# Layer norm, recurrent and convolution mixers, projection and routed expert layer

A Trainium2 kernel in raw Bass, and a series of changes to it. Each change is traced through the code, then its result is given.

The kernel normalises 256 rows of width 2048, projects them in 16 column chunks, runs a gated linear recurrence and a gated 31-tap convolution, and projects the result back in 8 output chunks. A second norm, a router, 16 expert pairs with overflow items and a third norm follow. The sync engine streams weights through `raw_slot` and then through a ring of 8 slots that reuse the mixers' memory. The tensor engine multiplies into PSUM banks, the scalar and vector engines empty them, and GpSimd computes low-order weight parts and some row work. Each engine has its own block, and every order between engines is a counted semaphore such as `w_used`, `out_taken`, `norm_ready` or `arrived`.

## The inputs

The reference program's inputs, by name, type and shape:

~~~text
x: float32 [1, 256, 2048]
ln_in_g: float32 [2048]
ln_in_b: float32 [2048]
w_in: float32 [1, 2048, 4096]
lru_conv_w: float32 [1, 4, 1024]
lru_conv_b: float32 [1, 1024]
lru_w_a: float32 [1, 16, 64, 64]
lru_b_a: float32 [1, 1024]
lru_w_x: float32 [1, 16, 64, 64]
lru_b_x: float32 [1, 1024]
lru_lambda: float32 [1, 1024]
conf_conv_w: float32 [1, 31, 1024]
conf_conv_b: float32 [1, 1024]
conf_ln_g: float32 [1, 1024]
conf_ln_b: float32 [1, 1024]
w_out: float32 [1, 2048, 2048]
ln1_g: float32 [1, 2048]
ln1_b: float32 [1, 2048]
router_group_w: float32 [1, 2048, 4]
router_group_b: float32 [1, 4]
router_expert_w: float32 [1, 2048, 32]
router_expert_b: float32 [1, 32]
exp_w_gate: float32 [1, 4, 8, 2048, 512]
exp_w_up: float32 [1, 4, 8, 2048, 512]
exp_w_down: float32 [1, 4, 8, 512, 2048]
ln2_g: float32 [1, 2048]
ln2_b: float32 [1, 2048]
~~~

## The kernel

This version passes the check below. Parts that the changes do not touch are left out, as marked.

~~~python
from contextlib import ExitStack
import concourse.bass as bass
from concourse import mybir
D = 2048
SEQ = 256
P = 128
TT = SEQ // P
KD = D // P
HALF = D // 2
CT = HALF // P
LRU_TAPS = 4
CONF_TAPS = 31
HEAD = 64
GROUPS = 4
PER_GROUP = 8
EXPERTS = GROUPS * PER_GROUP
F = D // 4
SLOTS = 64
BLOCKS = SEQ // SLOTS
ITEMS = (2 * SEQ - 1) // (SLOTS + 1)
ALPHA = 2.0 ** 0.25
EPS = 1e-5
LRU_C = 8.0
RING = 8
SLOT = 4096
MIX_SLOTS = 4
RAW = 2
PART = SLOT // 2
CHUNK = SLOT // KD
PAIRS = HALF // CHUNK
OUT_CHUNKS = D // CHUNK
GU_PIECES = 4
DOWN_PIECES = 2
KP = KD // GU_PIECES
PAIR = 2 * (GU_PIECES + DOWN_PIECES)
UNROLL = 2
BODY = UNROLL * PAIR
TURNS = BODY // RING
NPAIRS = EXPERTS // 2
LOOPS = NPAIRS // UNROLL
QUARTERS = 4
ROUNDS = 8
END_BANKS = (3, 0, 2)
ITEM_PIECES = GU_PIECES + DOWN_PIECES
VEC_COLS = 896
LAST_SLOT = 6
N_G0, N_B0, N_G1, N_B1 = (i * KD for i in range(4))
ROWS_N = 4 * KD
R_LCW = 0
R_LCB = R_LCW + LRU_TAPS * CT
R_BA, R_BX, R_LAM = R_LCB + CT, R_LCB + 2 * CT, R_LCB + 3 * CT
R_CCB, R_CLG, R_CLB = R_LCB + 4 * CT, R_LCB + 5 * CT, R_LCB + 6 * CT
ROWS_A = R_LCB + 7 * CT
R_CCW = ROWS_A
TAP_ROWS = CONF_TAPS * CT
IN_ORDER = [("value", 0), ("gate", 0), ("value", 1), ("gate", 1), ("x", 0), ("g", 0), ("value", 2), ("gate", 2),
            ("value", 3), ("gate", 3), ("x", 1), ("g", 1), ("x", 2), ("x", 3), ("g", 2), ("g", 3)]
QUARTER_OF = {"x": 0, "g": 1, "value": 2, "gate": 3}
def build(nc, io, out):
# ... lines 60 to 62 left out
    ALU = mybir.AluOpType
    ACT = mybir.ActivationFunctionType
    AX = mybir.AxisListType
    ctx = ExitStack()
    with ctx:
        def sb(name, shape, dt=f32):
            return ctx.enter_context(nc.sbuf_tensor(name, shape, dt))
        def sem(name):
            return ctx.enter_context(nc.semaphore(name))
        with ExitStack() as mixers:
            def early(name, shape, dt=f32):
                return mixers.enter_context(nc.sbuf_tensor(name, shape, dt))
# ... lines 75 to 108 left out
        psum = ctx.enter_context(nc.psum_tensor("psum", [P, 8, 512], f32))
# ... lines 110 to 182 left out
        hi_act = sem("hi_act")
        hi_vec = sem("hi_vec")
        h_lo_ready = sem("h_lo_ready")
        w_hi_ready = sem("w_hi_ready")
        w_lo_ready = sem("w_lo_ready")
        w_used = sem("w_used")
        tile_done = sem("tile_done")
        mix_hi = sem("mix_hi")
        mix_lo = sem("mix_lo")
        conf_sig_ready = sem("conf_sig_ready")
        glu_ready = sem("glu_ready")
        conv_ready = sem("conv_ready")
        mean_ready = sem("mean_ready")
# ... lines 196 to 270 left out
        def chunk_no(q, i):
            return IN_ORDER.index((q, i))
        def chunk_bank(q, i):
            return psum[:, chunk_no(q, i) % 4, :].rearrange("p (a b) -> p a b", a=2)
        def bank_part(f):
            return slice(None), slice(4 * (f % 4), 4 * (f % 4) + 4), slice(f // 4 * P, (f // 4 + 1) * P)
        def raw_part(j):
            slot, b = raw_slot[j // 2 % RAW], j % 2
            return slot[:, :, b * P:(b + 1) * P] if j < 2 * len(IN_ORDER) else slot[:, b * CT:(b + 1) * CT, :]
        def split_part(w, j):
            return w[:, j % 2, :].rearrange("p (k c) -> p k c", k=KD if j < 2 * len(IN_ORDER) else CT)
        def gather_bank(n, q):
            return 4 + q if isinstance(n, int) and n == 0 else 0
        block = ctx.enter_context(nc.Block())
        @block.sync
        def _(sp):
            for t in range(TT):
                sp.dma_start(rows[:, t, :], x_v[t]).then_inc(x_here[t], 16)
            def load_chunk(i, src):
                if i >= RAW:
                    sp.wait_ge(w_lo_ready, 2 * (i - RAW) + 2)
                sp.dma_start(raw_slot[i % RAW], src).then_inc(chunk_here[i % RAW], 16)
            for i, c in enumerate(in_cols):
                if i == 1:
                    sp.wait_ge(params_here, 16 * 10)
                load_chunk(i, w_in_v[:, :, c:c + CHUNK])
            def load_gu(s, q, expert, w):
                src = (w_gate_v, w_up_v)[w]
                sp.dma_start(gu_slot[s][:, w], src[bass.ds(expert, 1), q].rearrange("o p k f -> (o p) k f")).then_inc(arrived[s], 16)
            early_halves = [(s, w) for s in range(MIX_SLOTS, RING) for w in range(2)]
            for n in range(OUT_CHUNKS):
                load_chunk(len(in_cols) + n, w_out_v[:, :, n * CHUNK:(n + 1) * CHUNK])
                if n == 2:
                    sp.wait_ge(lru_done, PAIRS)
                    sp.wait_ge(conf_done, 1)
                if n >= 2:
                    for _ in range(1 if n < OUT_CHUNKS - 1 else len(early_halves)):
                        s, w = early_halves.pop(0)
                        load_gu(s, s - MIX_SLOTS, 1, w)
            def load(s, q, expert, down):
                if not down:
                    for w in range(2):
                        load_gu(s, q, expert, w)
                else:
                    for c in range(2):
                        sp.dma_start(down_slot[s][:, c], w_down_v[bass.ds(expert, 1), q, c].rearrange(
                            "o p d -> (o p) d")).then_inc(arrived[s], 16)
            def await_piece(n, j):
                pair, q = n + j // PAIR, j % PAIR
                if q < 2 * GU_PIECES:
                    sp.wait_ge(gu_used, pair * 2 * GU_PIECES + q + 1)
                elif q < 2 * GU_PIECES + 2:
                    sp.wait_ge(down_used, pair + 1)
                else:
                    sp.wait_ge(y_done, pair * 4 + 4)
            def load_body(g):
                for j in range(BODY):
                    s = j % RING
                    if isinstance(g, int) and g == 0 and j < RAW:
                        sp.wait_ge(w_lo_ready, 2 * (len(in_cols) + OUT_CHUNKS - RAW + s) + 2)
                    elif isinstance(g, int) and g == 0 and j < MIX_SLOTS:
                        sp.wait_ge(w_used, 2 * (len(in_cols) + OUT_CHUNKS))
                    elif isinstance(g, int) and g == 0 and j < RING:
                        continue
                    else:
                        await_piece(g * UNROLL, j - RING)
                    first, q = 2 * (g * UNROLL + j // PAIR), j % PAIR
                    if q < 2 * GU_PIECES:
                        load(s, q % GU_PIECES, first + q // GU_PIECES, False)
                    else:
# ... lines 341 to 344 left out
            def load_item(i):
                expert = sp.value_load(items[0:1, 1, bass.ds(i, 1)], min_val=0, max_val=EXPERTS - 1)
                for q in range(ITEM_PIECES):
                    if isinstance(i, int):
                        await_piece((LOOPS - 1) * UNROLL, BODY - RING + q)
                    elif q == 0:
                        sp.wait_ge(i_down, i)
                    load(q, q % GU_PIECES, expert, q >= GU_PIECES)
            sp.wait_ge(items_ready, 1)
            n_items = sp.value_load(items[0:1, 0, 0:1], min_val=0, max_val=ITEMS)
            with sp.If(n_items > 0):
                load_item(0)
            await_piece((LOOPS - 1) * UNROLL, BODY - RING + LAST_SLOT)
            sp.dma_start(gain2, io["ln2_g"][0].partition_broadcast(P)).then_inc(gain_here[2], 16)
            sp.dma_start(shift2, io["ln2_b"][0].partition_broadcast(P)).then_inc(gain_here[2], 16)
            with sp.If(n_items > 1):
                with sp.Fori(1, ITEMS) as i:
                    with sp.If(n_items > i):
                        load_item(i)
            for t, cols, part, n in ((0, slice(0, D), out_part, 1), (1, slice(0, VEC_COLS), out_part, 2),
                                     (1, slice(VEC_COLS, D), pool_part, 1)):
                sp.wait_ge(part, n)
                sp.dma_start(out_v[t][:, cols], total[:, t, cols]).then_inc(stored, 16)
            sp.wait_ge(stored, 16 * 3)
        @block.gpsimd
        def _(pool):
            nc.gpsimd.memset(ident[:, :], 0.0)
            nc.gpsimd.memset(before[:, :], 1.0).then_inc(zeroed, 1)
            pool.wait_ge(zeroed, 1)
            nc.gpsimd.affine_select(out=ident[:, :], in_=ident[:, :], compare_op=ALU.not_equal, fill=1.0,
                                    base=0, pattern=[[-1, P]], channel_multiplier=1)
            nc.gpsimd.affine_select(out=before[:, :], in_=before[:, :], compare_op=ALU.is_gt, fill=0.0,
                                    base=0, pattern=[[1, P]], channel_multiplier=-1)
            nc.gpsimd.memset(eps[:, :], EPS).then_inc(consts, 1)
            nc.gpsimd.memset(w_a, 0.0)
            nc.gpsimd.memset(w_x, 0.0).then_inc(zeroed, 1)
            pool.dma_start(gain0, io["ln_in_g"].partition_broadcast(P)).then_inc(gain_here[0], 16)
            pool.dma_start(shift0, io["ln_in_b"].partition_broadcast(P)).then_inc(gain_here[0], 16)
            pool.dma_start(router_w[:, :, 0:GROUPS], io["router_group_w"].rearrange("l (k p) g -> (l p) k g", p=P)).then_inc(gates_here, 16)
            pool.dma_start(router_w[:, :, GROUPS:], io["router_expert_w"].rearrange("l (k p) g -> (l p) k g", p=P)).then_inc(gates_here, 16)
            pool.dma_start(router_b[:, 0:GROUPS], io["router_group_b"][0].partition_broadcast(P)).then_inc(gates_here, 16)
            pool.dma_start(router_b[:, GROUPS:], io["router_expert_b"][0].partition_broadcast(P)).then_inc(gates_here, 16)
            pool.wait_ge(zeroed, 2)
            for dst, name in ((w_a, "lru_w_a"), (w_x, "lru_w_x")):
                for b in range(2):
                    src = io[name].rearrange("l (c b) i j -> (l b) i c j", b=2)[b]
                    pool.dma_start(dst[b * HEAD:(b + 1) * HEAD, :, b * HEAD:(b + 1) * HEAD], src).then_inc(gates_here, 16)
            nc.gpsimd.memset(glu[:, :, :, 0:CONF_TAPS - 1], 0.0)
            nc.gpsimd.memset(lru_in[:, :, :, 0:LRU_TAPS - 1], 0.0)
            nc.gpsimd.memset(ones[:, :], 1.0)
            nc.gpsimd.memset(mean_w[:, :], 1.0 / HALF)
            nc.gpsimd.iota(slot_id[:, :, :], pattern=[[1, SEQ]], base=1, channel_multiplier=0,
                           allow_small_or_imprecise_dtypes=True)
            nc.gpsimd.iota(item_no[:, :], pattern=[[1, ITEMS + 1]], base=1, channel_multiplier=0,
                           allow_small_or_imprecise_dtypes=True)
            nc.gpsimd.iota(flag_val[:, 0, :], pattern=[[1, EXPERTS], [0, 3]], base=0, channel_multiplier=0,
                           allow_small_or_imprecise_dtypes=True)
            nc.gpsimd.iota(flag_val[:, 1, :], pattern=[[0, EXPERTS], [1, 3]], base=1, channel_multiplier=0,
# ... lines 403 to 405 left out
            def lower_w(j):
                pool.wait_ge(w_hi_ready, j + 1)
                nc.gpsimd.tensor_tensor(split_part(w_lo, j), raw_part(j), split_part(w_hi, j), ALU.subtract).then_inc(w_lo_ready, 1)
            lower_w(0)
            for f in range(0, 4 * TT, 2):
                pool.wait_ge(hi_act, f // 2 + 1)
                part = bank_part(f)
                ins = nc.gpsimd.tensor_tensor(part_lo[part], h_in_t[part], part_hi[part], ALU.subtract)
            ins.then_inc(h_lo_ready, 1)
            for j in range(1, 2 * (len(IN_ORDER) + OUT_CHUNKS)):
                lower_w(j)
                if j == 2 * len(IN_ORDER) + 3:
                    pool.wait_ge(mix_lo, 2)
                    pool.dma_start(gain1, io["ln1_g"][0].partition_broadcast(P)).then_inc(gain_here[1], 16)
                    pool.dma_start(shift1, io["ln1_b"][0].partition_broadcast(P)).then_inc(gain_here[1], 16)
            pool.wait_ge(gain_here[1], 32)
            for t in range(TT):
                pool.wait_ge(norm_ready, TT + t + 1)
                pool.wait_ge(h2_turned, 4 * (t + 1))
                nc.gpsimd.tensor_tensor(rows[:, t, :], rows[:, t, :], gain1, ALU.mult).then_inc(h2_gained, 1)
            pool.wait_ge(h2_gained, TT)
            nc.gpsimd.tensor_tensor(rows[:, TT - 1, :], rows[:, TT - 1, :], shift1, ALU.add).then_inc(h2_ready, 1)
            for t in range(TT):
                pool.wait_ge(h2_ready, TT)
                ins = nc.gpsimd.tensor_scalar(out=total[:, t, :], in0=rows[:, t, :], scalar1=ALPHA, scalar2=0.0,
                                              op0=ALU.mult, op1=ALU.add)
            ins.then_inc(total_ready, 1)
            rest = total[:, TT - 1, VEC_COLS:]
            pool.wait_ge(gain_here[2], 32)
            pool.wait_ge(last_scaled, 1)
            nc.gpsimd.tensor_tensor(rest, rest, gain2[:, VEC_COLS:], ALU.mult).then_inc(pool_gained, 1)
            pool.wait_ge(pool_gained, 1)
            nc.gpsimd.tensor_tensor(rest, rest, shift2[:, VEC_COLS:], ALU.add).then_inc(pool_part, 1)
        @block.scalar
        def _(act):
            def load_rows(dst, name, r, n, done):
                src = io[name]
                src = src.rearrange("(c q) -> c q", q=P) if len(src.shape) == 1 else (
                    src.rearrange("l (c q) -> (l c) q", q=P) if len(src.shape) == 2 else
                    src.rearrange("l k (c q) -> (l k c) q", q=P))
                act.dma_start(dst[r:r + n, :], src).then_inc(done, 16)
            for name, r in (("ln_in_g", N_G0), ("ln_in_b", N_B0), ("ln1_g", N_G1), ("ln1_b", N_B1)):
                load_rows(raw_n, name, r, KD, norm_here)
# ... lines 449 to 456 left out
            for t in range(TT):
                act.wait_ge(var_ready, t + 1)
                nc.scalar.activation(rstd[:, t:t + 1], moments[:, t, 1:2], ACT.Sqrt, bias=eps[:, 0:1]).then_inc(root_ready, 1)
            def upper_w(j):
                if j % 2 == 0:
                    i = j // 2
                    act.wait_ge(chunk_here[i % RAW], 16 * (i // RAW + 1))
                if j >= 2:
                    act.wait_ge(w_used, j - 1)
                nc.scalar.copy(split_part(w_hi, j), raw_part(j)).then_inc(w_hi_ready, 1)
            act.wait_ge(norm_turned, 1)
            nc.scalar.copy(norm_p[:, :], psum[:, 3, 0:ROWS_N]).then_inc(norm_p_ready, 1)
            act.wait_ge(norm_p_ready, 1)
            def even_banks(dst, turned_sem, done, g, b, split=False):
                for f in range(0, 4 * TT, 2):
                    act.wait_ge(turned_sem, f + 1)
# ... lines 473 to 490 left out
            def conf_gate(i):
                act.wait_ge(w_used, 2 * chunk_no("gate", i) + 2)
                if i >= 2:
                    act.wait_ge(glu_ready, i - 1)
                nc.scalar.activation(conf_sig[:, i % 2], chunk_bank("gate", i), ACT.Sigmoid).then_inc(conf_sig_ready, 1)
            def lru_take(i):
                act.wait_ge(w_used, 2 * chunk_no("x", i) + 2)
                if i >= 2:
                    act.wait_ge(a_in_ready, i - 1)
                nc.scalar.copy(lru_in[:, i % 2, :, LRU_TAPS - 1:], chunk_bank("x", i)).then_inc(lru_in_ready, 1)
            def lru_gelu(i):
                act.wait_ge(w_used, 2 * chunk_no("g", i) + 2)
                if i >= 2:
                    act.wait_ge(lru_done, i - 1)
                nc.scalar.activation(gelu[:, i % 2], chunk_bank("g", i), ACT.Gelu_apprx_tanh).then_inc(gelu_ready, 1)
# ... lines 506 to 524 left out
            def lru_root(i):
                act.wait_ge(gap_ready, i + 1)
                nc.scalar.activation(a_th, a_sq, ACT.Sqrt).then_inc(scale_ready, 1)
            def conf_square(_):
                act.wait_ge(centred, 1)
                nc.scalar.activation(square, conv, ACT.Square).then_inc(square_ready, 1)
            def conf_deviation(_):
                act.wait_ge(cvar_ready, 1)
                nc.scalar.activation(conf_rstd, psum[:, 7, 0:SEQ], ACT.Sqrt, bias=eps[:, 0:1]).then_inc(conf_root, 1)
            behind = {5: [(conf_gate, 0)], 9: [(conf_gate, 1)], 11: [(lru_take, 0)], 13: [(lru_gelu, 0)],
                      17: [(conf_gate, 2)], 18: [(lru_decays, 0)], 21: [(conf_gate, 3)],
# ... lines 536 to 548 left out
            for c in range(CT):
                ins = nc.scalar.activation(mix_t[:, CT + c, :], conv[:, c], ACT.Silu, bias=chan[:, R_CLB + c:R_CLB + c + 1],
                                           scale=chan[:, R_CLG + c:R_CLG + c + 1])
            ins.then_inc(conf_done, 1)
            for j in range(first_out + 1, first_out + 2 * OUT_CHUNKS):
                upper_w(j)
            for t in range(TT):
                act.wait_ge(var_ready, TT + t + 1)
                nc.scalar.activation(rstd[:, t:t + 1], moments[:, t, 1:2], ACT.Sqrt, bias=eps[:, 0:1]).then_inc(root_ready, 1)
            even_banks(h_t, h2_turned, h2t_act, N_G1, N_B1)
            act.wait_ge(logits_t, 1)
            for t in range(TT):
                at = slice(t * SLOTS, t * SLOTS + GROUPS + EXPERTS)
                ins = nc.scalar.copy(router_t[at, :], psum[at, t, 0:P])
            ins.then_inc(logits_copied, 1)
            act.wait_ge(exps_in, 1)
            nc.scalar.activation(rt[:, 480:490], rt[:, 470:480], ACT.Exp).then_inc(exps_ready, 1)
            nc.scalar.activation(sig[:, 0:1], eps[:, :], ACT.Silu)
            def take_quarter(n, q):
                act.wait_ge(xg_gathered, n * QUARTERS + q + 1)
                bank = gather_bank(n, q)
                nc.scalar.copy(xg[:, q * 4:(q + 1) * 4, :], psum[:, bank, :].rearrange(
                    "p (k s) -> p k s", k=4)).then_inc(xg_copied, 1)
            def take_place(n, parity):
                act.wait_ge(place_turned, n + 1)
                nc.scalar.copy(place[:, parity, :], psum[:, 2, 0:SEQ]).then_inc(place_copied, 1)
            def silu(n, e):
                act.wait_ge(gu_used, (n * 2 + e + 1) * GU_PIECES)
                nc.scalar.activation(sig, psum[:, 1, 0:F // 2], ACT.Silu).then_inc(silu_done, 1)
            def take_hid(n, e):
                act.wait_ge(hid_turned, n * 2 + e + 1)
                nc.scalar.copy(hid_t[:, e], psum[:, 2, 0:2 * P].rearrange("p (c s) -> p c s", c=2)).then_inc(hid_copied, 1)
# ... lines 581 to 626 left out
        def _(dve):
            steps = [0]
            def step(ins):
                steps[0] += 1
                ins.then_inc(vec, 1)
                return steps[0]
            def link(ins):
                dve.wait_ge(vec, step(ins))
            V = nc.vector
            def moments_of(t, src, pieces, width):
                for i in range(pieces):
                    link(V.bn_stats(out=stats[:, t, i, :], in_=src[:, t, i * width:(i + 1) * width]))
                aggregate(t, pieces)
            def aggregate(t, pieces):
                V.bn_aggr(out=moments[:, t, :], in_=stats[:, t, 0:pieces, :].rearrange("p a b -> p (a b)")).then_inc(var_ready, 1)
            def standardise(t, n, src):
                dve.wait_ge(root_ready, n)
                link(V.reciprocal(rstd[:, t:t + 1], rstd[:, t:t + 1]))
                return V.tensor_scalar(out=src[:, t, :], in0=src[:, t, :], scalar1=moments[:, t, 0:1],
                                       scalar2=rstd[:, t:t + 1], op0=ALU.subtract, op1=ALU.mult)
# ... lines 647 to 651 left out
            def odd_banks(dst, turned_sem, done, g, b, split=False):
                for f in range(1, 4 * TT, 2):
                    dve.wait_ge(turned_sem, f + 1)
                    for k in range(4):
                        kk = 4 * (f % 4) + k
                        ins = V.tensor_scalar(out=dst[:, kk, (f // 4) * P:(f // 4 + 1) * P], in0=psum[:, 4 + f % 4, k * P:(k + 1) * P],
                                              scalar1=norm_p[:, g + kk:g + kk + 1], scalar2=norm_p[:, b + kk:b + kk + 1],
                                              op0=ALU.mult, op1=ALU.add)
                    ins.then_inc(done, 1)
                    if split:
                        dve.wait_ge(done, f // 2 + 1)
                        part = bank_part(f)
                        V.tensor_copy(part_hi[part], dst[part]).then_inc(hi_vec, 1)
# ... lines 665 to 712 left out
            def conf_conv(i):
                dve.wait_ge(conf_sig_ready, i + 1)
                V.tensor_tensor(glu[:, i % 2, :, CONF_TAPS - 1:], conf_sig[:, i % 2], chunk_bank("value", i), ALU.mult).then_inc(glu_ready, 1)
                dve.wait_ge(glu_ready, i + 1)
                return taps([conv[:, 2 * i + c] for c in range(2)], glu[:, i % 2], R_CCW, R_CCB, CONF_TAPS, i)
# ... lines 718 to 729 left out
            def lru_drive(i):
                b = i % 2
                dve.wait_ge(decays_ready, i + 1)
                dve.wait_ge(a_in_ready, i + 1)
                V.scalar_tensor_tensor(out=a_sq, in0=a_sq, scalar=1.0, in1=a_th, op0=ALU.add, op1=ALU.mult).then_inc(gap_ready, 1)
                link(V.tensor_tensor(drive, i_gate, a_in[:, b], ALU.mult))
# ... lines 736 to 746 left out
            def split_mix(first, n):
                part = (slice(None), slice(first, first + n))
                V.tensor_copy(part_hi[part], mix_t[part]).then_inc(mix_hi, 1)
                dve.wait_ge(mix_hi, mix_parts[0] + 1)
                mix_parts[0] += 1
                V.tensor_tensor(part_lo[part], mix_t[part], part_hi[part], ALU.subtract).then_inc(mix_lo, 1)
            mix_parts = [0]
            conf_conv(0)
# ... lines 755 to 760 left out
            m = conf_conv(3)
            dve.wait_ge(vec, m)
            V.tensor_copy(decay[:, 0, 0:1], conv[:, CT - 1, 0:1]).then_inc(conv_ready, 1)
            lru_conv(2)
# ... lines 765 to 780 left out
            lru_back(3)
            dve.wait_ge(w_used, 2 * len(IN_ORDER))
            dve.wait_ge(lru_done, PAIRS)
            split_mix(0, CT)
            dve.wait_ge(conf_done, 1)
            split_mix(CT, CT)
            for n in range(OUT_CHUNKS - 1):
                cols = slice(n * CHUNK, (n + 1) * CHUNK)
                dve.wait_ge(w_used, 2 * (len(IN_ORDER) + n) + 2)
                V.scalar_tensor_tensor(out=rows[:, :, cols], in0=rows[:, :, cols], scalar=ALPHA,
                                       in1=psum[:, 2 * (n % 4):2 * (n % 4) + 2, 0:CHUNK],
                                       op0=ALU.mult, op1=ALU.add).then_inc(out_taken, 1)
                dve.wait_ge(out_taken, n + 1)
                for t in range(TT):
                    m = step(V.bn_stats(out=stats[:, t, n, :], in_=rows[:, t, cols]))
            n = OUT_CHUNKS - 1
            cols = slice(n * CHUNK, (n + 1) * CHUNK)
            for t in range(TT):
                if t == 0:
                    dve.wait_ge(tile_done, 1)
                else:
                    dve.wait_ge(w_used, 2 * (len(IN_ORDER) + OUT_CHUNKS))
                V.scalar_tensor_tensor(out=rows[:, t, cols], in0=rows[:, t, cols], scalar=ALPHA,
                                       in1=psum[:, 2 * (n % 4) + t, 0:CHUNK], op0=ALU.mult, op1=ALU.add).then_inc(out_taken, 1)
                dve.wait_ge(out_taken, n + t + 1)
                link(V.bn_stats(out=stats[:, t, n, :], in_=rows[:, t, cols]))
                aggregate(t, 8)
                standardise(t, TT + t + 1, rows).then_inc(norm_ready, 1)
            odd_banks(h_t, h2_turned, h2t_vec, N_G1, N_B1)
            big = 1e30
            at = [EXPERTS]
            def small(*shape):
                n = 1
                for s in shape:
# ... lines 815 to 839 left out
            def wide(v, n):
                return v.to_broadcast([P, TT, n])
            def pick_first(dst, src, top, n):
                link(V.tensor_tensor(dst, src, wide(top, n), ALU.is_equal))
                for t in range(TT):
                    m = step(V.scalar_tensor_tensor(out=cand[:, t, 0:n], in0=number[:, 0:n], scalar=-64.0, in1=dst[:, t],
                                                    op0=ALU.add, op1=ALU.mult))
                dve.wait_ge(vec, m)
                link(V.tensor_reduce(out=first, in_=cand[:, :, 0:n], axis=AX.X, op=ALU.min))
                link(V.tensor_tensor(dst, cand[:, :, 0:n], wide(first, n), ALU.is_equal))
# ... lines 850 to 887 left out
            def one_hots(e_cols, w_cols, ids):
                for out_, cols in ((pick, e_cols), (pick_w, w_cols)):
                    for t in range(TT):
                        for e, column in enumerate(cols):
                            kw = dict(scalar2=None) if out_ is pick else dict(scalar2=weight[:, t, column], op1=ALU.mult)
                            ins = V.tensor_scalar(out=out_[:, t, e * SLOTS:(e + 1) * SLOTS], in0=ids, scalar1=rank[:, t, column],
                                                  op0=ALU.is_equal, **kw)
                    ins.then_inc(onehot_ready, 1)
            def pair_hots(n):
                cols = [slice(e, e + 1) if isinstance(n, int) and n == 0 else bass.ds(2 * n + e, 1) for e in range(2)]
                one_hots(cols, cols, slot_id[:, 0, :])
            def item_hots(i):
                expert = dve.value_load(items[0:1, 1, bass.ds(i, 1)], min_val=0, max_val=EXPERTS - 1)
                block_no = dve.value_load(items[0:1, 2, bass.ds(i, 1)], min_val=0, max_val=BLOCKS - 1)
                column = bass.ds(expert, 1)
                one_hots([column], [column, column], slot_id[:, bass.ds(block_no, 1), :].rearrange("p o s -> p (o s)"))
            def add_round(n, r, bank=3, stat=False):
                t, q = r // 4, r % 4
                dve.wait_ge(scattered, n * ROUNDS + r + 1)
                dst = total[:, t, q * 512:(q + 1) * 512]
                V.tensor_tensor(dst, dst, psum[:, bank, :], ALU.add).then_inc(added, 1)
                if stat:
                    dve.wait_ge(added, n * ROUNDS + r + 1)
                    V.bn_stats(out=stats[:, t, q, :], in_=dst).then_inc(stat_done, 1)
            def hidden(n, e):
                dve.wait_ge(silu_done, n * 2 + e + 1)
                V.tensor_tensor(hid[:, e], sig, psum[:, 1, F // 2:F], ALU.mult).then_inc(hid_ready, 1)
# ... lines 915 to 956 left out
            def item(i):
# ... lines 958 to 962 left out
                for r in range(4):
# ... lines 964 to 969 left out
                    for b in range(2):
                        V.bn_stats(out=stats[:, t, 2 * b + half, :], in_=dst[:, b, :]).then_inc(stat_done, 1)
            with dve.If(n_items > 0):
                item(0)
# ... lines 974 to 979 left out
            for t in range(TT):
                aggregate(t, 4)
            dve.wait_ge(gain_here[2], 32)
            dve.wait_ge(root_ready, 3 * TT)
            V.reciprocal(rstd[:, :], rstd[:, :]).then_inc(rstd_ready, 1)
            dve.wait_ge(rstd_ready, 1)
            V.scalar_tensor_tensor(out=offset[:, :], in0=moments[:, TT - 1, 0:1], scalar=-1.0, in1=rstd[:, TT - 1:TT],
                                   op0=ALU.mult, op1=ALU.mult).then_inc(rstd_ready, 1)
            for t, cols in ((0, slice(0, D)), (1, slice(0, VEC_COLS))):
                V.scalar_tensor_tensor(out=total[:, t, cols], in0=total[:, t, cols], scalar=moments[:, t, 0:1],
                                       in1=gain2[:, cols], op0=ALU.subtract, op1=ALU.mult).then_inc(gained, 1)
                dve.wait_ge(gained, t + 1)
                V.scalar_tensor_tensor(out=total[:, t, cols], in0=total[:, t, cols], scalar=rstd[:, t:t + 1],
                                       in1=shift2[:, cols], op0=ALU.mult, op1=ALU.add).then_inc(out_part, 1)
        @block.tensor
        def _(pe):
            def mm(dst, lhs, rhs, first, last):
                return nc.tensor.matmul(dst, lhs, rhs, start=first, stop=last)
            pe.wait_ge(consts, 1)
            pe.wait_ge(norm_here, 16 * 4)
            nc.tensor.transpose(psum[:, 3, 0:ROWS_N], raw_n[:, :], ident[0:ROWS_N, 0:ROWS_N]).then_inc(norm_turned, 1)
            def turn_rows(ready, base, done):
                for f in range(8):
                    if f % 4 == 0:
                        pe.wait_ge(ready, base + f // 4 + 1)
                    if f == 3 and done is h2_turned:
                        pe.wait_ge(out_taken, OUT_CHUNKS + 1)
                    if f >= 4:
                        if f % 2 == 0:
                            pe.wait_ge(ht_act if done is h_turned else h2t_act, (f - 4) // 2 + 1)
                        else:
                            pe.wait_ge(ht_vec if done is h_turned else h2t_vec, (f - 4) // 2 + 1)
                    for k in range(4):
                        kk = 4 * (f % 4) + k
                        ins = nc.tensor.transpose(psum[:, 4 + f % 4, k * P:(k + 1) * P],
                                                  rows[:, f // 4, kk * P:(kk + 1) * P], ident[:, :])
                    ins.then_inc(done, 1)
            turn_rows(norm_ready, 0, h_turned)
            pe.wait_ge(params_here, 16 * 10)
# ... lines 1019 to 1025 left out
            def project(i):
                if i >= 4:
                    q, j = IN_ORDER[i - 4]
                    pe.wait_ge({"value": glu_ready, "gate": conf_sig_ready, "x": lru_in_ready, "g": gelu_ready}[q], j + 1)
                for c in range(2):
                    j = 2 * i + c
                    pe.wait_ge(w_hi_ready, j + 1)
                    for n, (w, part) in enumerate(((w_hi, part_hi), (w_hi, part_lo), (w_lo, part_hi))):
# ... lines 1034 to 1037 left out
                        for k in range(KD):
                            ins = mm(psum[:, i % 4, c * SEQ:(c + 1) * SEQ], split_part(w, j)[:, k, :], part[:, k, :],
                                     n == 0 and k == 0, n == 2 and k == KD - 1)
                    ins.then_inc(w_used, 1)
            def lru_gates(i):
                pe.wait_ge(a_in_ready, i + 1)
                if i >= 1:
                    pe.wait_ge(decays_ready, i)
                for bank, w in ((4, w_a), (5, w_x)):
                    for c in range(2):
                        ins = mm(psum[:, bank, c * SEQ:(c + 1) * SEQ], w[:, 2 * i + c, :], a_in[:, i % 2, c], True, True)
                ins.then_inc(gates_ready, 1)
            def channel_mean(bank, src):
                for c in range(CT):
                    ins = mm(psum[:, bank, 0:SEQ], mean_w[:, :], src[:, c], c == 0, c == CT - 1)
                return ins
            for i, (q, j) in enumerate(IN_ORDER):
                project(i)
                if (q, j) == ("gate", 2):
                    pe.wait_ge(gates_here, 16 * 8)
                    lru_gates(0)
                elif (q, j) == ("g", 1):
                    lru_gates(1)
                elif (q, j) == ("x", 3):
                    lru_gates(2)
                    pe.wait_ge(conv_ready, 1)
                    channel_mean(6, conv).then_inc(mean_ready, 1)
                elif (q, j) == ("g", 2):
                    pe.wait_ge(square_ready, 1)
                    channel_mean(7, square).then_inc(cvar_ready, 1)
                    lru_gates(3)
            for n in range(OUT_CHUNKS):
                i = len(in_cols) + n
                if n >= 4:
                    pe.wait_ge(out_taken, n - 3)
                elif n == 0:
                    pe.wait_ge(lru_in_ready, PAIRS)
                elif n == 1:
                    pe.wait_ge(gelu_ready, PAIRS)
                elif n == 2:
                    pe.wait_ge(decays_ready, PAIRS)
                else:
                    pe.wait_ge(conf_root, 1)
                for b in range(2):
                    j = 2 * i + b
                    pe.wait_ge(w_hi_ready, j + 1)
                    pe.wait_ge(mix_hi, b + 1)
                    products = ((part_hi, w_hi), (part_lo, w_hi), (part_hi, w_lo))
                    steps = [(m, t) for m in range(3) for t in range(TT)]
                    if n == OUT_CHUNKS - 1 and b == 1:
                        steps.sort(key=lambda step: step[1])
                    for m, t in steps:
                        part, w = products[m]
                        if m == 1:
                            pe.wait_ge(mix_lo, b + 1)
                        if m == 2:
                            pe.wait_ge(w_lo_ready, j + 1)
                        for k in range(CT):
                            ins = mm(psum[:, 2 * (n % 4) + t, 0:CHUNK], part[:, b * CT + k, t * P:(t + 1) * P],
                                     split_part(w, j)[:, k, :], b == 0 and m == 0 and k == 0,
                                     b == 1 and m == 2 and k == CT - 1)
                        if (m, t) != steps[-1] and m == 2 and n == OUT_CHUNKS - 1 and b == 1:
                            ins.then_inc(tile_done, 1)
                    ins.then_inc(w_used, 1)
            n = GROUPS + EXPERTS
            turn_rows(norm_ready, TT, h2_turned)
            for k in range(KD):
                if k % 4 == 0:
                    pe.wait_ge(h2t_vec if k // 4 % 2 else h2t_act, k // 8 + 3)
                for t in range(TT):
                    ins = mm(psum[t * SLOTS:t * SLOTS + n, t, 0:P], router_w[:, k, :], h_t[:, k, t * P:(t + 1) * P], k == 0, k == KD - 1)
# ... lines 1109 to 1118 left out
            mm(psum[:, 3, 0:EXPERTS], ones[:, :], mask[:, 0], True, False)
            mm(psum[:, 3, 0:EXPERTS], ones[:, :], mask[:, 1], False, True).then_inc(ranks_ready, 1)
            def gather(n, q):
                if q == 0:
                    pe.wait_ge(onehot_ready, 2 * n + 1)
                bank = gather_bank(n, q)
                if isinstance(n, int) and n == 0:
                    pe.wait_ge(h2_ready, TT)
                else:
                    pe.wait_ge(xg_copied, n * QUARTERS + q)
                for k in range(4):
                    kk = 4 * q + k
                    for t in range(TT):
                        ins = mm(psum[:, bank, k * P:(k + 1) * P], rows[:, t, kk * P:(kk + 1) * P], pick[:, t, :], t == 0, t == TT - 1)
                ins.then_inc(xg_gathered, 1)
            def turn_place(n):
                pe.wait_ge(onehot_ready, 2 * n + 2)
                for t in range(TT):
                    ins = nc.tensor.transpose(psum[:, 2, t * P:(t + 1) * P], pick_w[:, t, :], ident[:, :])
                ins.then_inc(place_turned, 1)
            def scatter_round(n, r, parity, bank=3):
                if r < 4:
                    pe.wait_ge(y_copied, n * 4 + r + 1)
                t, q = r // 4, r % 4
                mm(psum[:, bank, :], place[:, parity, t * P:(t + 1) * P], y_sb[:, q, :], True, True).then_inc(scattered, 1)
            def turn_hid(n, e):
                pe.wait_ge(hid_ready, n * 2 + e + 1)
                for c in range(2):
                    ins = nc.tensor.transpose(psum[:, 2, c * P:(c + 1) * P], hid[:, e, c * P:(c + 1) * P], ident[:, :])
                ins.then_inc(hid_turned, 1)
            def gate_up(slot, k, kk, bank, cols):
                for b in range(2):
                    ins = mm(psum[b * SLOTS:(b + 1) * SLOTS, bank, :], xg[:, kk, cols],
                             gu_slot[slot][:, :, k, b * F // 2:(b + 1) * F // 2], kk == 0, kk == KD - 1)
                return ins
            def body(g, first=False):
                for u in range(UNROLL):
                    n = g * UNROLL + u
                    scatters = not (first and u == 0)
                    def here(q):
                        j = u * PAIR + q
                        s = j % RING
                        pe.wait_ge(arrived[s], g * TURNS * 32 + 32 * (j // RING + 1))
                        return s
                    starts = first and u == 0
# ... lines 1164 to 1167 left out
                    for e in range(2):
                        if e == 1:
                            pe.wait_ge(hid_ready, n * 2 + 1)
                        for q in range(GU_PIECES):
                            s = here(e * GU_PIECES + q)
                            if starts and e == 0:
                                pe.wait_ge(xg_copied, q + 1)
                            for k in range(KP):
                                ins = gate_up(s, k, q * KP + k, 1, slice(e * SLOTS, (e + 1) * SLOTS))
                            ins.then_inc(gu_used, 1)
                            if starts and e == 0:
                                for later in {0: (1, 2), 1: (3,)}.get(q, ()):
                                    gather(0, later)
                                if q == 2:
                                    turn_place(0)
                            if scatters:
                                r = e * 4 + q
                                if not (isinstance(g, int) and n == 1 and r == 0):
                                    pe.wait_ge(added, (n - 1) * ROUNDS + r)
                                scatter_round(n - 1, r, (u + 1) % 2)
                            if e == 1 and q == 1:
# ... lines 1189 to 1197 left out
                        def down(c, i):
                            for e in range(2):
                                ins = mm(psum[e * SLOTS:(e + 1) * SLOTS, 4 + i, :], hid_t[:, e, c, q * SLOTS:(q + 1) * SLOTS],
                                         down_slot[s[e]][:, c, i * 512:(i + 1) * 512], q == 0 and c == 0, q == 1 and c == 1)
                            return ins
# ... lines 1203 to 1222 left out
            def item_gate_up(i, q):
                pe.wait_ge(arrived[q], i * 32 + 32 * LOOPS * TURNS + 32)
                for k in range(KP):
                    ins = gate_up(q, k, q * KP + k, 1, slice(0, SLOTS))
                if q == GU_PIECES - 1:
                    ins.then_inc(i_gu, 1)
# ... lines 1229 to 1275 left out
INPUTS = ["x", "ln_in_g", "ln_in_b", "w_in", "lru_conv_w", "lru_conv_b", "lru_w_a", "lru_b_a", "lru_w_x", "lru_b_x",
# ... lines 1277 to 1279 left out
def kernel(**inputs):
# ... lines 1281 to 1285 left out
    for name in INPUTS:
        a = np.ascontiguousarray(inputs[name])
        arrays[f"in_{name}"] = a
        io[name] = nc.dram_tensor(f"in_{name}", a.shape, mybir.dt.from_np(a.dtype), kind="ExternalInput").ap()
    out = nc.dram_tensor("out_0", (1, SEQ, D), mybir.dt.float32, kind="ExternalOutput").ap()
# ... lines 1291 to 1294 left out
~~~

## The check

Each version is built for the chip and then run in the instruction-level simulator with its race detector on. The run must end, and the outputs must be finite and agree with the reference within bounds. A version can fail by a data race (a PSUM bank conflict among them), a semaphore race, a deadlock, NaN or inf, wrong values, a read of memory that it has not written, or a refusal by the build. The simulator fills memory that was never written with NaN and refuses most reads of bytes that still belong to an earlier tile.

## Change 1, to the kernel above

This one passes the check and is taken as given; some later changes start from it.

~~~diff
--- before.py
+++ after.py
@@ -294,23 +294,13 @@
                 if i == 1:
                     sp.wait_ge(params_here, 16 * 10)
                 load_chunk(i, w_in_v[:, :, c:c + CHUNK])
-            def load_gu(s, q, expert, w):
-                src = (w_gate_v, w_up_v)[w]
-                sp.dma_start(gu_slot[s][:, w], src[bass.ds(expert, 1), q].rearrange("o p k f -> (o p) k f")).then_inc(arrived[s], 16)
-            early_halves = [(s, w) for s in range(MIX_SLOTS, RING) for w in range(2)]
             for n in range(OUT_CHUNKS):
                 load_chunk(len(in_cols) + n, w_out_v[:, :, n * CHUNK:(n + 1) * CHUNK])
-                if n == 2:
-                    sp.wait_ge(lru_done, PAIRS)
-                    sp.wait_ge(conf_done, 1)
-                if n >= 2:
-                    for _ in range(1 if n < OUT_CHUNKS - 1 else len(early_halves)):
-                        s, w = early_halves.pop(0)
-                        load_gu(s, s - MIX_SLOTS, 1, w)
             def load(s, q, expert, down):
                 if not down:
-                    for w in range(2):
-                        load_gu(s, q, expert, w)
+                    for w, src in enumerate((w_gate_v, w_up_v)):
+                        sp.dma_start(gu_slot[s][:, w], src[bass.ds(expert, 1), q].rearrange(
+                            "o p k f -> (o p) k f")).then_inc(arrived[s], 16)
                 else:
                     for c in range(2):
                         sp.dma_start(down_slot[s][:, c], w_down_v[bass.ds(expert, 1), q, c].rearrange(
@@ -331,7 +321,8 @@
                     elif isinstance(g, int) and g == 0 and j < MIX_SLOTS:
                         sp.wait_ge(w_used, 2 * (len(in_cols) + OUT_CHUNKS))
                     elif isinstance(g, int) and g == 0 and j < RING:
-                        continue
+                        sp.wait_ge(lru_done, PAIRS)
+                        sp.wait_ge(conf_done, 1)
                     else:
                         await_piece(g * UNROLL, j - RING)
                     first, q = 2 * (g * UNROLL + j // PAIR), j % PAIR
@@ -563,7 +554,6 @@
             ins.then_inc(logits_copied, 1)
             act.wait_ge(exps_in, 1)
             nc.scalar.activation(rt[:, 480:490], rt[:, 470:480], ACT.Exp).then_inc(exps_ready, 1)
-            nc.scalar.activation(sig[:, 0:1], eps[:, :], ACT.Silu)
             def take_quarter(n, q):
                 act.wait_ge(xg_gathered, n * QUARTERS + q + 1)
                 bank = gather_bank(n, q)
@@ -1175,11 +1165,10 @@
                             for k in range(KP):
                                 ins = gate_up(s, k, q * KP + k, 1, slice(e * SLOTS, (e + 1) * SLOTS))
                             ins.then_inc(gu_used, 1)
-                            if starts and e == 0:
-                                for later in {0: (1, 2), 1: (3,)}.get(q, ()):
-                                    gather(0, later)
-                                if q == 2:
-                                    turn_place(0)
+                            if starts and e == 0 and q < 3:
+                                gather(0, q + 1)
+                            elif starts and e == 0:
+                                turn_place(0)
                             if scatters:
                                 r = e * 4 + q
                                 if not (isinstance(g, int) and n == 1 and r == 0):
~~~

## Change 2, on top of change 1

~~~diff
--- before.py
+++ after.py
@@ -186,7 +186,6 @@
         w_hi_ready = sem("w_hi_ready")
         w_lo_ready = sem("w_lo_ready")
         w_used = sem("w_used")
-        tile_done = sem("tile_done")
         mix_hi = sem("mix_hi")
         mix_lo = sem("mix_lo")
         conf_sig_ready = sem("conf_sig_ready")
@@ -774,7 +773,7 @@
             split_mix(0, CT)
             dve.wait_ge(conf_done, 1)
             split_mix(CT, CT)
-            for n in range(OUT_CHUNKS - 1):
+            for n in range(OUT_CHUNKS):
                 cols = slice(n * CHUNK, (n + 1) * CHUNK)
                 dve.wait_ge(w_used, 2 * (len(IN_ORDER) + n) + 2)
                 V.scalar_tensor_tensor(out=rows[:, :, cols], in0=rows[:, :, cols], scalar=ALPHA,
@@ -783,18 +782,10 @@
                 dve.wait_ge(out_taken, n + 1)
                 for t in range(TT):
                     m = step(V.bn_stats(out=stats[:, t, n, :], in_=rows[:, t, cols]))
-            n = OUT_CHUNKS - 1
-            cols = slice(n * CHUNK, (n + 1) * CHUNK)
-            for t in range(TT):
-                if t == 0:
-                    dve.wait_ge(tile_done, 1)
-                else:
-                    dve.wait_ge(w_used, 2 * (len(IN_ORDER) + OUT_CHUNKS))
-                V.scalar_tensor_tensor(out=rows[:, t, cols], in0=rows[:, t, cols], scalar=ALPHA,
-                                       in1=psum[:, 2 * (n % 4) + t, 0:CHUNK], op0=ALU.mult, op1=ALU.add).then_inc(out_taken, 1)
-                dve.wait_ge(out_taken, n + t + 1)
-                link(V.bn_stats(out=stats[:, t, n, :], in_=rows[:, t, cols]))
+            dve.wait_ge(vec, m)
+            for t in range(TT):
                 aggregate(t, 8)
+            for t in range(TT):
                 standardise(t, TT + t + 1, rows).then_inc(norm_ready, 1)
             odd_banks(h_t, h2_turned, h2t_vec, N_G1, N_B1)
             big = 1e30
@@ -992,8 +983,6 @@
                 for f in range(8):
                     if f % 4 == 0:
                         pe.wait_ge(ready, base + f // 4 + 1)
-                    if f == 3 and done is h2_turned:
-                        pe.wait_ge(out_taken, OUT_CHUNKS + 1)
                     if f >= 4:
                         if f % 2 == 0:
                             pe.wait_ge(ht_act if done is h_turned else h2t_act, (f - 4) // 2 + 1)
@@ -1072,22 +1061,16 @@
                     j = 2 * i + b
                     pe.wait_ge(w_hi_ready, j + 1)
                     pe.wait_ge(mix_hi, b + 1)
-                    products = ((part_hi, w_hi), (part_lo, w_hi), (part_hi, w_lo))
-                    steps = [(m, t) for m in range(3) for t in range(TT)]
-                    if n == OUT_CHUNKS - 1 and b == 1:
-                        steps.sort(key=lambda step: step[1])
-                    for m, t in steps:
-                        part, w = products[m]
+                    for m, (part, w) in enumerate(((part_hi, w_hi), (part_lo, w_hi), (part_hi, w_lo))):
                         if m == 1:
                             pe.wait_ge(mix_lo, b + 1)
                         if m == 2:
                             pe.wait_ge(w_lo_ready, j + 1)
-                        for k in range(CT):
-                            ins = mm(psum[:, 2 * (n % 4) + t, 0:CHUNK], part[:, b * CT + k, t * P:(t + 1) * P],
-                                     split_part(w, j)[:, k, :], b == 0 and m == 0 and k == 0,
-                                     b == 1 and m == 2 and k == CT - 1)
-                        if (m, t) != steps[-1] and m == 2 and n == OUT_CHUNKS - 1 and b == 1:
-                            ins.then_inc(tile_done, 1)
+                        for t in range(TT):
+                            for k in range(CT):
+                                ins = mm(psum[:, 2 * (n % 4) + t, 0:CHUNK], part[:, b * CT + k, t * P:(t + 1) * P],
+                                         split_part(w, j)[:, k, :], b == 0 and m == 0 and k == 0,
+                                         b == 1 and m == 2 and k == CT - 1)
                     ins.then_inc(w_used, 1)
             n = GROUPS + EXPERTS
             turn_rows(norm_ready, TT, h2_turned)
~~~

The change removes tile_done and the per-tile handling of the last output chunk, so one loop takes all chunks before both tiles are aggregated and standardised. Two things are to be checked: whether turn_rows writes psum banks 6 and 7 only after the vector engine has read the last chunk, and whether the wait on vec for m covers every bn_stats that aggregate reads.

Chunk 7 lies in psum banks 2 * (7 % 4) = 6 and 7. One `scalar_tensor_tensor` now reads both, after `w_used` at 48, which rises on tile 1's last matmul; the Trainium skill ("TensorE: Matmul & The Clock Gate") states that matmuls complete in program order, so tile 0 is complete too. The read raises `out_taken` to 8 and the vector engine waits for 8. `turn_rows` reaches banks 6 and 7 at `f` = 2 and 3, behind `norm_ready` at TT + 1 = 3. That third count comes from `standardise`, later in the vector engine's order than the wait for 8, so both banks have been read. The remaining tensor waits, `n - 3`, ask for at most 4.

Every `bn_stats` of this loop goes through `step`, which adds one to `vec` and returns the running total. After the loop `m` is the number of the call for `n` = 7, `t` = 1, and `vec` reaches it only when all earlier counted instructions have ended. All 8 entries of both tiles are written before `aggregate`. Both aggregates precede the waits on `root_ready` at 3 and 4, so `var_ready` reaches what the scalar engine needs.

Verdict: it passes the check.

Result: the version passed the check.

## Change 3, on top of change 1

~~~diff
--- before.py
+++ after.py
@@ -790,9 +790,8 @@
                     dve.wait_ge(tile_done, 1)
                 else:
                     dve.wait_ge(w_used, 2 * (len(IN_ORDER) + OUT_CHUNKS))
-                V.scalar_tensor_tensor(out=rows[:, t, cols], in0=rows[:, t, cols], scalar=ALPHA,
-                                       in1=psum[:, 2 * (n % 4) + t, 0:CHUNK], op0=ALU.mult, op1=ALU.add).then_inc(out_taken, 1)
-                dve.wait_ge(out_taken, n + t + 1)
+                link(V.scalar_tensor_tensor(out=rows[:, t, cols], in0=rows[:, t, cols], scalar=ALPHA,
+                                            in1=psum[:, 2 * (n % 4) + t, 0:CHUNK], op0=ALU.mult, op1=ALU.add))
                 link(V.bn_stats(out=stats[:, t, n, :], in_=rows[:, t, cols]))
                 aggregate(t, 8)
                 standardise(t, TT + t + 1, rows).then_inc(norm_ready, 1)
~~~

The change orders the last output chunk's scalar_tensor_tensor before its bn_stats through link and vec, in place of an increment of and wait on out_taken. Two things are to be checked: whether the wait by link on vec makes rows complete before bn_stats reads it, and whether out_taken reaches every value awaited elsewhere, including OUT_CHUNKS + 1 in turn_rows.

`link` is `dve.wait_ge(vec, step(ins))`: `step` lets the instruction add one to `vec`, and the vector engine waits for that total before its next instruction. Each tile's `scalar_tensor_tensor` has therefore written its 256 columns of `rows` when `bn_stats` reads them, and `bn_stats` has ended before `aggregate`. The first place holds.

In the version it starts from, `out_taken` counts 7 in the loop over `range(OUT_CHUNKS - 1)` and 2 in the block for the last chunk, 9 in all. The diff removes those 2. The tensor engine's waits at `n - 3` ask for at most 4 and pass. In `turn_rows(norm_ready, TT, h2_turned)` it passes `norm_ready` at 3, turns `f` = 0, 1 and 2, brings `h2_turned` to 3, and at `f` = 3 waits for `out_taken` at OUT_CHUNKS + 1 = 9. The count is 7.

The vector engine, in `odd_banks`, passes `h2_turned` at 2 and parks at `f` = 3 on 4. GpSimd waits for 4 as well. The fourth count comes only from the turn that stands behind `out_taken`, so neither side moves again.

Verdict: it deadlocks.

Result: the version deadlocked.

~~~text
DeadlockException: Deadlock detected!
simulate(): machine quiescent with 38 timeline(s) still parked — deadlock:
  core 0 I-130: parked on SemWait { wait: SyncWait { sync_type: semaphore, id: 182, ant_name: Some("gu_used"), wait_mode: sem_ge_imm, wait_value: Some(1), wait_reg: None }, receive_overhead_ns: 0 }
  core 0 I-2013: parked on SemWait { wait: SyncWait { sync_type: semaphore, id: 168, ant_name: Some("h2_turned"), wait_mode: sem_ge_imm, wait_value: Some(4), wait_reg: None }, receive_overhead_ns: 7 }
  core 0 I-2014: parked on DeviceAcquire { device: Engine { engine: DVE, component: WAIT_STAGE }, role: OTHER, parts: DeviceParts { mask: 65535, mode: 0 } }
  core 0 I-2015: parked on DeviceAcquire { device: Engine { engine: DVE, component: WAIT_STAGE }, role: OTHER, parts: DeviceParts { mask: 65535, mode: 0 } }
[cut]
~~~

## Change 4, on top of change 2

~~~diff
--- before.py
+++ after.py
@@ -186,6 +186,7 @@
         w_hi_ready = sem("w_hi_ready")
         w_lo_ready = sem("w_lo_ready")
         w_used = sem("w_used")
+        tile_done = sem("tile_done")
         mix_hi = sem("mix_hi")
         mix_lo = sem("mix_lo")
         conf_sig_ready = sem("conf_sig_ready")
@@ -773,7 +774,7 @@
             split_mix(0, CT)
             dve.wait_ge(conf_done, 1)
             split_mix(CT, CT)
-            for n in range(OUT_CHUNKS):
+            for n in range(OUT_CHUNKS - 1):
                 cols = slice(n * CHUNK, (n + 1) * CHUNK)
                 dve.wait_ge(w_used, 2 * (len(IN_ORDER) + n) + 2)
                 V.scalar_tensor_tensor(out=rows[:, :, cols], in0=rows[:, :, cols], scalar=ALPHA,
@@ -782,10 +783,18 @@
                 dve.wait_ge(out_taken, n + 1)
                 for t in range(TT):
                     m = step(V.bn_stats(out=stats[:, t, n, :], in_=rows[:, t, cols]))
-            dve.wait_ge(vec, m)
-            for t in range(TT):
+            n = OUT_CHUNKS - 1
+            cols = slice(n * CHUNK, (n + 1) * CHUNK)
+            for t in range(TT):
+                if t == 0:
+                    dve.wait_ge(tile_done, 1)
+                else:
+                    dve.wait_ge(w_used, 2 * (len(IN_ORDER) + OUT_CHUNKS))
+                V.scalar_tensor_tensor(out=rows[:, t, cols], in0=rows[:, t, cols], scalar=ALPHA,
+                                       in1=psum[:, 2 * (n % 4) + t, 0:CHUNK], op0=ALU.mult, op1=ALU.add).then_inc(out_taken, 1)
+                dve.wait_ge(out_taken, n + t + 1)
+                link(V.bn_stats(out=stats[:, t, n, :], in_=rows[:, t, cols]))
                 aggregate(t, 8)
-            for t in range(TT):
                 standardise(t, TT + t + 1, rows).then_inc(norm_ready, 1)
             odd_banks(h_t, h2_turned, h2t_vec, N_G1, N_B1)
             big = 1e30
@@ -983,6 +992,8 @@
                 for f in range(8):
                     if f % 4 == 0:
                         pe.wait_ge(ready, base + f // 4 + 1)
+                    if f == 3 and done is h2_turned:
+                        pe.wait_ge(out_taken, OUT_CHUNKS + 1)
                     if f >= 4:
                         if f % 2 == 0:
                             pe.wait_ge(ht_act if done is h_turned else h2t_act, (f - 4) // 2 + 1)
@@ -1035,21 +1046,20 @@
                 if (q, j) == ("gate", 2):
                     pe.wait_ge(gates_here, 16 * 8)
                     lru_gates(0)
-                elif (q, j) == ("g", 1):
-                    lru_gates(1)
+                elif q == "g" and 1 <= j < 3:
+                    lru_gates(j)
                 elif (q, j) == ("x", 3):
-                    lru_gates(2)
                     pe.wait_ge(conv_ready, 1)
                     channel_mean(6, conv).then_inc(mean_ready, 1)
-                elif (q, j) == ("g", 2):
-                    pe.wait_ge(square_ready, 1)
-                    channel_mean(7, square).then_inc(cvar_ready, 1)
-                    lru_gates(3)
+            lru_gates(3)
+            pe.wait_ge(square_ready, 1)
+            channel_mean(7, square).then_inc(cvar_ready, 1)
             for n in range(OUT_CHUNKS):
                 i = len(in_cols) + n
                 if n >= 4:
                     pe.wait_ge(out_taken, n - 3)
                 elif n == 0:
+                    pe.wait_ge(gelu_ready, 3)
                     pe.wait_ge(lru_in_ready, PAIRS)
                 elif n == 1:
                     pe.wait_ge(gelu_ready, PAIRS)
~~~

The change has the vector engine take the last output chunk per tile behind tile_done, restores the out_taken wait in turn_rows, and moves lru_gates(2), lru_gates(3) and channel_mean(7, square) later. Two things are to be checked: whether the moved calls form no cycle of waits with the scalar and vector orders, and whether tile_done is incremented once tile 0's last matmul is done.

`lru_gates(2)` waits for `a_in_ready` at 3 and `decays_ready` at 2, `lru_gates(3)` for 4 and 3, and `channel_mean(7, square)` for `square_ready`, which `conf_square` raises after `centred`. The new wait on `gelu_ready` at 3 needs `lru_gelu(2)`, hence `w_used` at 30 and `lru_done` at 1. The projections of x 2, x 3 and g 2, the earlier gates and `channel_mean(6, conv)` all stand before the waits they feed. In the lines printed, these waits ask for nothing that the tensor engine issues after them, and this place does not decide.

The version it starts from has no name `tile_done`. The diff brings back its declaration and the wait `dve.wait_ge(tile_done, 1)`, and leaves the output loop's matmuls as they were, with `ins.then_inc(w_used, 1)` as their only increment. `tile_done` stays at 0.

The vector engine takes chunks 0 to 6 and parks on `tile_done`. The tensor engine finishes chunk 7, since its `out_taken` waits end at 4, and enters `turn_rows(norm_ready, TT, h2_turned)`. There `f` = 0 waits for `norm_ready` at 3. It holds 2, and the third comes from `standardise`, behind the parked wait.

Verdict: it deadlocks.

Result: the version deadlocked.

~~~text
DeadlockException: Deadlock detected!
simulate(): machine quiescent with 61 timeline(s) still parked — deadlock:
  core 0 I-130: parked on SemWait { wait: SyncWait { sync_type: semaphore, id: 182, ant_name: Some("gu_used"), wait_mode: sem_ge_imm, wait_value: Some(1), wait_reg: None }, receive_overhead_ns: 0 }
  core 0 I-1988: parked on SemWait { wait: SyncWait { sync_type: semaphore, id: 140, ant_name: Some("tile_done"), wait_mode: sem_ge_imm, wait_value: Some(1), wait_reg: None }, receive_overhead_ns: 7 }
  core 0 I-1990: parked on DeviceAcquire { device: Engine { engine: DVE, component: WAIT_STAGE }, role: OTHER, parts: DeviceParts { mask: 65535, mode: 0 } }
  core 0 I-1992: parked on DeviceAcquire { device: Engine { engine: DVE, component: WAIT_STAGE }, role: OTHER, parts: DeviceParts { mask: 65535, mode: 0 } }
[cut]
~~~
